# A change to a kernel

A Trainium2 kernel in raw Bass. Each change is traced through the code before it is run; then its result is given, and at the end why.

## The inputs

From the reference program:

~~~python
D_MODEL = 1024
BATCH = 1
SEQ = 512
DEPTH = 1
CHUNK = 64
Q_BLOCK = 128
N_MEM = 256
MIX_WIDTH = D_MODEL
FOX_WIDTH = MIX_WIDTH // 2
HGRN_WIDTH = MIX_WIDTH - FOX_WIDTH
FOX_HEAD_DIM = 64
FOX_HEADS = FOX_WIDTH // FOX_HEAD_DIM
HGRN_KEY_DIM = 128
HGRN_HEADS = HGRN_WIDTH // HGRN_KEY_DIM
HGRN_VAL_DIM = HGRN_WIDTH // HGRN_HEADS
X_HEADS = 4
X_HEAD_DIM = D_MODEL // X_HEADS
D_FF = 4 * D_MODEL
EPS = 1e-6
SPLITS = (FOX_WIDTH, FOX_WIDTH, FOX_WIDTH, FOX_HEADS, HGRN_WIDTH, HGRN_WIDTH, HGRN_WIDTH, HGRN_WIDTH)
IN_COLS = sum(SPLITS)
CONV_CH = D_MODEL
CONV_K = 31
D_INNER = 2 * D_MODEL
HEAD_DIM = 64
N_HEADS = D_INNER // HEAD_DIM
N_GROUPS = 8
HEADS_PER_GROUP = N_HEADS // N_GROUPS
D_STATE = 128
SSM_CONV_K = 4
XBC_CH = D_INNER + 2 * N_GROUPS * D_STATE
FFN_HIDDEN = ((8 * D_MODEL // 3 + 255) // 256) * 256
RMS_EPS = 1e-6
LN_EPS = 1e-5
OFF_Z = 2 * CONV_CH
OFF_XBC = OFF_Z + D_INNER
OFF_DT = OFF_XBC + XBC_CH
OFF_GATE = OFF_DT + N_HEADS
def setup_inputs(seed=0):
    out = dict(first_inputs(seed))
    for name, value in second_inputs(seed + 1).items():
        if name != "x":
            out[name + "_2"] = value
    return out
def setup_inputs(seed=0):
    import zlib
    import numpy as np
    out = dict(_drawn_inputs(seed))
    spreads = {}
    factors = {'hgrn_lb_logits': 7.492,
     'hgrn_norm_g': 4.696,
     'norm_x_g': 8.0,
     'norm_mem_g': 8.0,
     'gate_b_2': 8.0,
     'glu_b_2': 5.726,
     'conv_dw_b_2': 3.191,
     'conv_ln_b_2': 6.3,
     'conv_pw_b_2': 3.911,
     'ssm_conv_b_2': 2.914,
     'norm_ff_g': 8.0}
    for name, (base, spread) in spreads.items():
        noise = np.random.default_rng([zlib.crc32(name.encode()), seed]).standard_normal(out[name].shape)
        drawn = base * np.exp(spread * noise) if base else spread * noise
        out[name] = jnp.asarray(drawn.astype(out[name].dtype))
    for name, factor in factors.items():
        out[name] = (out[name] * factor).astype(out[name].dtype)
    return out
~~~

## The kernel

This version passes the check below. Parts that the changes do not touch are left out, as marked.

~~~python
from contextlib import ExitStack
import concourse.bass as bass
from concourse import mybir
import numpy as np
P = 128
S = 512
D = 1024
KT = D // P
TT = S // P
NMEM = 256
MT = NMEM // P
EPS = 1e-6
# ... lines 13 to 15 left out
HG = 4
# ... lines 17 to 26 left out
NSH = GROUPS * HPG
FF2 = 2816
F2T = FF2 // P
CHUNK2 = [8, 8, 6]
STRIP = KT * P
# ... lines 32 to 39 left out
def stream():
    at, out = {}, []
    def add(name, items):
        at[name] = len(out)
# ... lines 44 to 73 left out
AT, STREAM = stream()
NS = len(STREAM)
# ... lines 76 to 91 left out
def constants():
# ... lines 93 to 106 left out
    c[:, COFF["eps"]:COFF["eps"] + 3] = [[EPS, LN_EPS, EPS * EPS]]
# ... lines 108 to 118 left out
def strips_done(fills, lead=0):
    done, k = {-1: list(range(lead // KT))}, lead
    for s, n in enumerate(fills):
        done[s] = list(range(k // KT, (k + n) // KT))
        k += n
    return done
FOX_DONE = strips_done([n for f in FILLS for n in f])
MEM_DONE = strips_done(MEM_FILLS, sum(MEM_LEAD.values()))
DIRECT = list(range(4)) + [AT["mem"] + m for m in range(0, 2 * KT, 2)]
# ... lines 128 to 133 stand in the diff
def lows(j):
    return sum(n % 4 == j % 4 for n in range(j + 1) if n not in SUBBED)
def direct_turn(j):
    return sum(d % 4 == j % 4 for d in DIRECT if d <= j)
def block_kernel(nc, xT, memT, weights, weights6, vectors, consts, scratch, spill, outT):
    with ExitStack() as ctx:
        def sb(name, shape, dt=F32):
            return ctx.enter_context(nc.sbuf_tensor(name, shape, dt))
        sems = {}
        def sem(name):
            if name not in sems:
                sems[name] = ctx.enter_context(nc.semaphore(name))
            return sems[name]
# ... lines 147 to 149 left out
        NRAW = 2
        raw = [sb(f"raw{s}", [P, STRIP]) for s in range(NRAW)]
        wh = [sb(f"wh{s}", [P, STRIP], F32R) for s in range(4)]
        with ExitStack() as low_views:
            wl = [low_views.enter_context(nc.sbuf_tensor(f"wl{s}", [P, STRIP], F32R)) for s in range(4)]
# ... lines 155 to 161 left out
        ssum = sb("ssum", [P, S])
        std = sb("std", [P, S])
        sq = sb("sq", [P, 2, S])
        xt = sb("xt", [P, 2, S])
        small = sb("small", [P, 256])
        with nc.sbuf_tensor("arena_r", [P, ARENA], F32R) as arena_r:
            pass
        arena = sb("arena", [P, ARENA])
        with nc.sbuf_tensor("XBh", [P, KT * S], F32R) as xbh, nc.sbuf_tensor("XBl", [P, KT * S], F32R) as xbl:
            XB = (xbh, xbl)
        early = sb("early", [P, 2 * KT * S])
# ... lines 173 to 182 left out
        bank = [ctx.enter_context(nc.psum_tensor(f"bank{s}", [P, S], F32)) for s in range(4)]
        work = [ctx.enter_context(nc.psum_tensor(f"work{s}", [P, S], F32)) for s in range(4)]
        def V(name, t=0, n=1):
            return vec[:, VOFF[name] + t:VOFF[name] + t + n]
        def C(name, t=0):
            return cst[:, COFF[name] + t * P:COFF[name] + (t + 1) * P]
        ones, ident, tri = C("ones"), C("ident"), C("tri")
        reset = cst[:, COFF["reset"]:COFF["reset"] + S]
        def tile(a, n, w=S):
            if isinstance(n, int):
                return a[:, n * S:n * S + w]
            return a[:, bass.ds(n * S, w)]
        def blocks(a):
            return a.rearrange("p (a b) -> p a b", b=P)
        at = [0]
# ... lines 198 to 203 left out
        at = [0]
# ... lines 205 to 211 left out
        at = [r1]
        memk = carve(arena, at, KT * NMEM)
        at = [r1 + 2 * HG * S]
        memv = carve(arena, at, MT, D)
        at = [0]
        xqf, xP = carve(arena, at, KT * S), carve(arena, at, 4, NMEM)
        at = [r1 + HG * S]
# ... lines 219 to 221 left out
        at = [0]
# ... lines 223 to 234 left out
        gates = [lev[:, 0:S], lev[:, S:2 * S], acs, rstd[:, :], zs2[:, 0, 0, :], zs2[:, 0, 1, :],
                 xt[:, 0, :], xt[:, 1, :]]
        fsq, fsum = Mm, cbm
        dts, cols = carve(arena, at, TT, NSH), carve(arena, at, TT, NSH)
        at = [r5]
        acc = carve(arena, at, KT * S)
        mu, rs2 = carve(arena, at, S), carve(arena, at, S)
# ... lines 242 to 248 left out
        s_gq, s_gg, s_nr = small[:, 228:236], small[:, 236:244], small[:, 244:248]
        dl = small[:, 68 + 3 * NSH:68 + 5 * NSH].rearrange("p (c h) -> p c h", c=2)
        raw_ready = [sem(f"raw_ready{s}") for s in range(NRAW)]
        raw_free, strip_done = [sem(f"raw_free{s}") for s in range(NRAW)], sem("strip_done")
        w_lo = [sem(f"w_lo{s}") for s in range(4)]
        w_in, w_rounded, w_sub = {s: sem(f"w_in{s}") for s in range(4)}, sem("w_rounded"), sem("w_sub")
        bank_free = [sem(f"bank_free{s}") for s in range(4)]
        wk_done = [sem(f"wk_done{s}") for s in range(4)]
        wk_free = [sem(f"wk_free{s}") for s in range(4)]
        x_ready, h_upd, sq_done, ssum_rdy = sem("x_ready"), sem("h_upd"), sem("sq_done"), sem("ssum_rdy")
        loaded, const_rdy, hi_done = sem("loaded"), sem("const_rdy"), sem("hi_done")
        HI = {n: KT * k for k, n in enumerate(["in", "mem", "w_out", "xo", "pre", "conv", "mix", "ffn"])}
        XN, SQN, NORM = {}, {}, {}
        nx = nsq = nn = 0
        for name, tiles, sqs, norms in [
            ("in", KT, KT, 1), ("mem", KT, 0, 1), ("rec", 4, 0, 0), ("fox", 4, 0, 0), ("w_out", KT, KT, 1),
# ... lines 265 to 271 stand in the diff
        uses, used = {}, [0] * 4
        def wait_full(eng, key):
            b, n = uses[key]
            eng.wait_ge(wk_done[b], n + 1)
            return work[b]
        def free(ins, key):
            ins.then_inc(wk_free[uses[key][0]], 1)
        def wait_read(eng, key):
            b, n = uses[key]
            eng.wait_ge(wk_free[b], n + 1)
        block = ctx.enter_context(nc.Block())
        @block.tensor
        def _(pe):
            mm, turn = nc.tensor.matmul, nc.tensor.transpose
            def low_ready(j, i=None, per=4):
                if j in SUBBED:
                    pe.wait_ge(w_sub, SUBBED.index(j) + 1)
                else:
                    pe.wait_ge(w_lo[j % 4], val(16 * lows(j), i, 4 * per))
            def strip(j, X, kts=range(KT), xn=None, i=None, per=4, w=S):
                s = j % 4
                low_ready(j, i, per)
                if j >= 4 or i is not None:
                    pe.wait_ge(bank_free[s], val(j // 4, i, per // 4))
                for n, k in enumerate(kts):
                    if xn is not None:
                        pe.wait_ge(x_ready, val(xn[n] + 1, i, KT))
                    hi, lo = wh[s][:, k * P:(k + 1) * P], wl[s][:, k * P:(k + 1) * P]
                    mm(bank[s][:, 0:w], hi, tile(X[0], k, w), start=(n == 0), stop=False)
                    mm(bank[s][:, 0:w], hi, tile(X[1], k, w), start=False, stop=False)
                    last = mm(bank[s][:, 0:w], lo, tile(X[0], k, w), start=False, stop=(n == len(kts) - 1))
                last.then_inc(strip_done, 1)
            def strip_part(j, X, kts, first=False, last=False, xn=None):
                b = j % 4
                if first:
                    low_ready(j)
                    pe.wait_ge(bank_free[b], j // 4)
                for n, k in enumerate(kts):
                    if xn is not None:
                        pe.wait_ge(x_ready, xn[k] + 1)
                    hi, lo = wh[b][:, k * P:(k + 1) * P], wl[b][:, k * P:(k + 1) * P]
                    mm(bank[b][:, :], hi, tile(X[0], k), start=(first and n == 0), stop=False)
                    mm(bank[b][:, :], hi, tile(X[1], k), start=False, stop=False)
                    ins = mm(bank[b][:, :], lo, tile(X[0], k), start=False, stop=(last and n == len(kts) - 1))
                if last:
                    ins.then_inc(strip_done, 1)
            def strips_abreast(j, count, X, xn):
                for n in range(j, j + count):
                    low_ready(n)
                    pe.wait_ge(bank_free[n % 4], n // 4)
                for k in range(KT):
                    pe.wait_ge(x_ready, xn[k] + 1)
                    for s in [n % 4 for n in range(j, j + count)]:
                        hi, lo = wh[s][:, k * P:(k + 1) * P], wl[s][:, k * P:(k + 1) * P]
# ... lines 326 to 328 left out
                        if k == KT - 1:
                            last.then_inc(strip_done, 1)
            def tiles_from(name, n=KT):
                return [XN[name] + k for k in range(n)]
            def work_bank(key, b):
                uses[key] = (b, used[b])
                if used[b]:
                    pe.wait_ge(wk_free[b], used[b])
                used[b] += 1
                return work[b]
            def norm(k, b=3):
                w = work_bank(("norm", k), b)
                pe.wait_ge(ssum_rdy, k + 1)
                mm(w[:, :], ones, ssum[:, :], start=True, stop=True).then_inc(wk_done[b], 1)
            def norm_cols(k, done=None, total=None, between=None):
                w = work_bank(("norm", k), 3)
                pe.wait_ge(ssum_rdy, k + 1)
                parts = [(total or ssum)] + ([] if done is None else [sq[:, 1, :]])
                for n, part in enumerate(parts):
                    if n:
                        if between:
                            between()
                        pe.wait_ge(sq_done, done)
                    for c in range(TT):
                        last = mm(w[:, c:c + 1], part[:, c * P:(c + 1) * P], ones[:, 0:1], start=(n + c == 0),
                                  stop=(n == len(parts) - 1 and c == TT - 1))
                last.then_inc(wk_done[3], 1)
            def norm_spread(k, n, b=2):
                w = work_bank(("spread", k), b)
                pe.wait_ge(sem("n_rr"), n)
                for c in range(TT):
                    last = mm(w[:, c * P:(c + 1) * P], s_nr[:, c:c + 1].broadcast_to([P, P]), ident, start=True, stop=True)
                last.then_inc(wk_done[b], 1)
            def turn_tile(key, b, src, n=TT):
# ... lines 363 to 365 left out
                last.then_inc(wk_done[b], 1)
# ... lines 367 to 369 left out
            def thin_strip(j):
                s = j % 4
                pe.wait_ge(sem("thin"), 1)
                pe.wait_ge(bank_free[s], j // 4)
# ... lines 374 to 389 left out
            def fill(name, n, xn=None, w=S):
                for _ in range(n):
# ... lines 392 to 400 left out
                    hi, lo = wh[b][:, k * P:(k + 1) * P], wl[b][:, k * P:(k + 1) * P]
# ... lines 402 to 548 left out
            def x_out(k):
# ... lines 550 to 555 left out
                for c in range(MT):
                    hi, lo = [v[:, c, k * P:(k + 1) * P] for v in (memvh, memvl)]
# ... lines 558 to 574 left out
                    turn_tile(("xt", u - 1), 2, xP[:, (u - 1) % 4, :], MT)
# ... lines 576 to 611 left out
            def last_rows():
                w = work_bank("aend", 3)
                wait_read(pe, "dacs")
                mm(w[:, 0:3 * NSH], ident[:, P - 1:P].broadcast_to([P, P]), cols[:, 0:3, :].rearrange("p c h -> p (c h)"),
                   start=True, stop=True).then_inc(wk_done[3], 1)
            def group_turns(g):
# ... lines 618 to 626 left out
                last.then_inc(wk_done[3], 1)
                turn_tile(("x", g, 1), 1, x[1])
            def group_states(g):
                wait_read(pe, ("b", g))
                pe.wait_ge(sem("g_xde"), g + 1)
                for q in range(2):
# ... lines 633 to 636 left out
                    last.then_inc(wk_done[q], 1)
            def pair_out(g, q):
# ... lines 639 to 652 left out
                last.then_inc(wk_done[q], 1)
            def group_sums(g):
# ... lines 655 to 658 left out
                last.then_inc(wk_done[3], 1)
            def group_spread(g):
# ... lines 661 to 665 left out
                last.then_inc(wk_done[3], 1)
# ... lines 667 to 694 left out
            for n in range(KT):
                strip(AT["ssmout1"] + n, XB, xn=tiles_from("y1") if n == 0 else None)
                if n == 2:
                    norm(NORM["conv"])
                if n == 6:
                    norm(NORM["conv"] + 1)
            for n in range(KT):
                strip(AT["gconv"] + n, XA)
            for n in range(KT):
                strip(AT["pw"] + n, XB, xn=tiles_from("conv") if n == 0 else None)
            for n in range(KT):
                strip(AT["w_out2"] + n, XA, xn=tiles_from("mix") if n == 0 else None)
                if n == 0:
                    norm_spread(NORM["pre"], 2, 1)
            norm_cols(NORM["post"], SQN["post"] + KT)
            norm_spread(NORM["post"], 3)
            for c, nt in enumerate(CHUNK2):
                if c == 0:
                    strips_abreast(AT["gu0"], 3, XA, tiles_from("ffn"))
                    strip_part(AT["gu0"] + 3, XA, range(2), first=True)
                    norm_cols(NORM["ffn"])
                    strip_part(AT["gu0"] + 3, XA, range(2, 5))
                    norm_spread(NORM["ffn"], 4)
                    strip_part(AT["gu0"] + 3, XA, range(5, KT), last=True)
                    for n in range(4, 2 * nt):
                        strip(AT["gu0"] + n, XA)
                else:
# ... lines 722 to 744 stand in the diff
                sp.dma_start(wraw[j][:, :], weights[j]).then_inc(w_in[j], 16)
            def load_input(q):
                sp.dma_start(h[:, q * 2 * S:(q + 1) * 2 * S], xT[:, q * 2 * S:(q + 1) * 2 * S])\
                    .then_inc(sem(f"h_in{q}"), 16)
            sp.dma_start(vec[:, :], vectors).then_inc(sem("vec_loaded"), 16)
            load_first(0)
            load_input(0)
            load_input(1)
            load_first(1)
# ... lines 754 to 756 left out
            sp.dma_start(cst[:, :], consts).then_inc(loaded, 16)
            load_first(3)
            def load(j):
                a = staged_before(j)
                if a > 1:
                    sp.wait_ge(raw_free[a % 2], a // 2)
                w = weights[j] if j < NS_FULL else weights6[j - NS_FULL]
                sp.dma_start(raw[a % 2][:, 0:w.shape[1]], w).then_inc(raw_ready[a % 2], 16)
            def load_direct(j):
                sp.wait_ge(strip_done, j - 3)
                sp.dma_start(wraw[j % 4][:, :], weights[j]).then_inc(w_in[j % 4], 16)
# ... lines 768 to 774 left out
                load_direct(d)
            for j in range(n, first):
                load(j)
            a = staged_before(first)
            with sp.Fori(0, (NS_FULL - first) // 2) as i:
                for u in range(2):
                    sp.wait_ge(raw_free[u], i + a // 2)
                    sp.dma_start(raw[u][:, :], weights[bass.ds(i * 2 + (first + u), 1), :, :].rearrange("a p n -> (a p) n"))\
                        .then_inc(raw_ready[u], 16)
# ... lines 784 to 790 stand in the diff
                else:
# ... lines 792 to 797 stand in the diff
                w = weights[j] if j < NS_FULL else weights6[j - NS_FULL]
                a = staged_before(j)
                pool.wait_ge(raw_free[a % 2], a // 2 + 1)
                pool.dma_start(wl[j % 4][:, 0:w.shape[1]], w, accum_op=ALU.add).then_inc(w_lo[j % 4], 16)
# ... lines 802 to 807 stand in the diff
            ROUND_AT = {(AT["mem"] - 1 if d == AT["mem"] + 2 else d - 2): d for d in DIRECT[4:]}
            def high(j, i=None, per=4):
                a = staged_before(j)
                act.wait_ge(raw_ready[a % 2], val(16 * (a // 2 + 1), i, 8 * per))
                if j in LOCAL:
                    act_(wh[j % 4][:, :], raw[a % 2][:, :], ACT.Copy).then_inc(w_rounded, 1)
                    return
                act_(wh[j % 4][:, :], raw[a % 2][:, :], ACT.Copy)
                act_(wl[j % 4][:, :], raw[a % 2][:, :], ACT.Copy, scale=-1.0).then_inc(raw_free[a % 2], 1)
            def round_direct(j):
                act.wait_ge(w_in[j % 4], 16 * direct_turn(j))
                act_(wh[j % 4][:, :], wraw[j % 4][:, :], ACT.Copy).then_inc(w_rounded, 1)
            def step(j, i=None, per=4, last=False):
                if j + 4 < NS and not last and j + 4 not in DIRECT:
                    act.wait_ge(strip_done, val(j + 1, i, per))
# ... lines 823 to 825 left out
            def square(src, t, k, w=S):
                act.wait_ge(h_upd, k + 1)
                act_(sq[:, t % 2, 0:w], src, ACT.Square).then_inc(sq_done, 1)
            def high_tile(src, g, t, k, w=S):
                act.wait_ge(h_upd, k + 1)
                act_(tile(XA[0], t, w), src, ACT.Identity, scale=g).then_inc(hi_done, 1)
                act_(sq[:, t % 2, 0:w], src, ACT.Square).then_inc(sq_done, 1)
            def root(k, b=3, scale=1.0 / D, eps=EPS, dst=std, w=S):
                ps = wait_full(act, ("norm", k))
                free(act_(dst[:, 0:w], ps[:, 0:w], ACT.Sqrt, bias=eps_ap(eps), scale=scale), ("norm", k))
            def root_cols(k, eps=EPS):
                ps = wait_full(act, ("norm", k))
                free(act_(s_nr, ps[:, 0:TT], ACT.Sqrt, bias=eps_ap(eps), scale=1.0 / D), ("norm", k))
            def root_table():
                act_(s_tmp[:, 24:25], s_tmp[:, 24:25], ACT.Sqrt)
            def eps_ap(e):
                return cst[:, COFF["eps"] + EPS_AT[e]:COFF["eps"] + EPS_AT[e] + 1]
            def in_high(t):
                if t % 2 == 0:
                    act.wait_ge(sem(f"h_in{t // 2}"), 16)
                act_(tile(XA[0], t), tile(h, t), ACT.Identity, scale=V("mix_g", t)).then_inc(hi_done, 1)
# ... lines 847 to 855 left out
            for half in range(2):
                for t in range(4 * half, 4 * half + 4):
                    act_(in_sq[t], tile(h, t), ACT.Square).then_inc(sq_done, 1)
# ... lines 859 to 861 left out
            act_(neg_bf[:, :], C("neg"), ACT.Copy).then_inc(const_rdy, 1)
# ... lines 863 to 874 left out
            for n in range(3 * HG + 1):
                step(AT["hgrn"] + n)
                t = n % 4
                if n < 4:
                    act.wait_ge(sem("hg_raw"), n + 1)
                    act_(tile(hb, t), tile(hkk, t), ACT.Sigmoid)
                    act_(tile(hkk, t), tile(hkk, t), ACT.Sigmoid, scale=-1.0).then_inc(sem("hg_sig"), 1)
# ... lines 882 to 884 left out
                elif n == 8:
                    act.wait_ge(sem("f_abs"), 1)
                    act_(fa[0:FH, :], fa[0:FH, :], ACT.Exp, scale=-1.0).then_inc(sem("f_exp"), 1)
# ... lines 888 to 1068 left out
            act.wait_ge(sem("n_rr"), 1)
# ... lines 1070 to 1092 left out
            def spread(n):
# ... lines 1094 to 1096 left out
                    .then_inc(sem("spread"), 16)
            def leave(ins, j):
                ins.then_inc(bank_free[j % 4], 1)
            def group_in(g, k):
                j = AT["ssd", g, k]
                late = (g, k) in SPREAD_FIRST
# ... lines 1103 to 1134 left out
            def exps(g, q):
                n, hd = 2 * g + q, 4 * g + 2 * q
                act.wait_ge(sem("spread"), 16 * (n + 1))
                for hh in range(2):
                    for c in range(TT):
                        act_(Mm[:, hh, c * P:(c + 1) * P], Ab[:, hh, c * P:(c + 1) * P], ACT.Relu, scale=-1.0,
                             bias=cols[:, c, hd + hh:hd + hh + 1])
# ... lines 1142 to 1149 left out
            def y_square(g, q):
                act.wait_ge(sem("g_y"), 2 * g + q + 1)
                ins = act_(sq[:, q, :], zs2[:, g % 2, q, :], ACT.Square)
# ... lines 1153 to 1167 left out
            for g in range(-1, GROUPS):
                for k in range(6):
# ... lines 1170 to 1176 left out
                    if g + 1 < GROUPS:
                        group_in(g + 1, k)
                        for t in OUT0_AT.get((g + 1, k), []):
                            j = AT["out0", t]
                            step(j)
                            act.wait_ge(strip_done, j + 1)
# ... lines 1183 to 1207 left out
            act.dma_start(acc.rearrange("p (a b) -> p a b", a=KT), spill).then_inc(sem("acc_in"), 16)
# ... lines 1209 to 1212 left out
            for n in range(KT):
                step(AT["ssmout1"] + n)
                if n == 2:
                    ps = wait_full(act, ("norm", NORM["conv"]))
# ... lines 1217 to 1225 left out
            for t in range(KT):
                if t % 4 == 0:
                    step(AT["gconv"] + t // 4)
                act.wait_ge(strip_done, AT["ssmout1"] + KT)
# ... lines 1230 to 1234 left out
            for t in range(KT):
                step(AT["pw"] + t)
                act.wait_ge(sem("mixed"), t + 1)
                act_(tile(XA[0], t), tile(acc, t), ACT.Copy).then_inc(hi_done, 1)
            for n in range(KT):
# ... lines 1240 to 1244 left out
                act.wait_ge(strip_done, j + 1)
                if n == 0:
                    act.wait_ge(x_ready, XN["mix"] + KT)
                act.wait_ge(h_upd, SQN["post"] + n + 1)
                act_(sq[:, n % 2, :], bank[j % 4][:, :], ACT.Square).then_inc(sq_done, 1)
                leave(act_(cv(n), bank[j % 4][:, :], ACT.Copy), j)
            act.drain().then_inc(sem("post_in"), 1)
            root_cols(NORM["post"])
            step(AT["w_out2"] + KT - 1)
            for n in range(KT):
                act.wait_ge(h_upd, SQN["ffn"] + n + 1)
                act_(tile(XA[0], n), tile(h, n), ACT.Identity, scale=V("ffn_g", n)).then_inc(hi_done, 1)
                act_(tile(acc, n), tile(h, n), ACT.Square).then_inc(sq_done, 1)
            for n in range(2):
                step(AT["gu0"] + n)
            root_cols(NORM["ffn"])
            def act_gate(c, k, u, i=None):
                if i is not None or c or u > 1:
                    step(AT[f"gu{c}"] + u, i)
                if u % 2 == 0:
                    n = (0 if i is None else i * 2) + (k + u // 2 + 1)
                    act.wait_ge(sem("ff_g"), n)
                    act_(sq[:, u // 2 % 2, :], xt[:, u // 2 % 2, :], ACT.Sigmoid).then_inc(sem("ff_s"), 1)
            k = 0
            for c, nt in enumerate(CHUNK2):
                turns = nt // 2
                if c == 0:
                    for u in range(2 * nt):
                        act_gate(0, 0, u)
                else:
                    with act.Fori(0, turns) as i:
                        for u in range(4):
# ... lines 1277 to 1292 stand in the diff
            TTop, STT, TS = nc.vector.tensor_tensor, nc.vector.scalar_tensor_tensor, nc.vector.tensor_scalar
            copy = nc.vector.tensor_copy
            def taken(j, i=None, per=4):
                dve.wait_ge(strip_done, val(j + 1, i, per))
                return bank[j % 4]
            def leave(ins, j):
                ins.then_inc(bank_free[j % 4], 1)
            def sub_direct(j):
                if j in DIRECT:
                    dve.wait_ge(w_rounded, SUBBED.index(j) + 1)
                    TTop(wl[j % 4][:, :], wraw[j % 4][:, :], wh[j % 4][:, :].bitcast(F32), ALU.subtract).then_inc(w_sub, 1)
            def sub_local(j):
                if j in LOCAL:
                    a = staged_before(j)
                    dve.wait_ge(w_rounded, SUBBED.index(j) + 1)
                    TTop(wl[j % 4][:, :], raw[a % 2][:, :], wh[j % 4][:, :].bitcast(F32), ALU.subtract).then_inc(w_sub, 1)
# ... lines 1309 to 1313 left out
            def sum_square(t, k, w=S):
                dve.wait_ge(sq_done, k + 1)
                if t == 0:
                    copy(ssum[:, 0:w], sq[:, 0, 0:w])
                else:
                    TTop(ssum[:, 0:w], ssum[:, 0:w], sq[:, t % 2, 0:w], ALU.add)
                dve.drain()
# ... lines 1321 to 1325 left out
            def invert(k, dst, w=S):
                dve.drain().then_inc(ssum_rdy, 1)
                wait_read(dve, ("norm", k))
                nc.vector.reciprocal(dst[:, 0:w], std[:, 0:w])
                dve.drain()
            def cols_recip(k):
                wait_read(dve, ("norm", k))
                nc.vector.reciprocal(s_nr, s_nr)
                dve.drain().then_inc(sem("n_rr"), 1)
            def residual(n, name, j, g=None, sums=True):
                ps = taken(j)
                leave(TTop(tile(h, n), tile(h, n), ps[:, :], ALU.add), j)
                dve.drain().then_inc(h_upd, 1)
# ... lines 1339 to 1348 left out
            def in_sum(t):
                dve.wait_ge(sq_done, SQN["in"] + t + 1)
# ... lines 1351 to 1368 left out
            dve.drain().then_inc(h_upd, KT)
            dve.drain().then_inc(ssum_rdy, 1)
# ... lines 1371 to 1377 left out
            wait_read(dve, ("norm", NORM["in"]))
            nc.vector.reciprocal(rstd[:, :], std[:, :])
            dve.drain()
            def fox_in(n):
# ... lines 1382 to 1384 left out
                if name == "fv":
                    dve.wait_ge(wk_done[2] if t >= 2 else wk_done[t % 2], uses[("fv", t - 2) if t >= 2 else ("gi", t + 2)][1] + 1)
# ... lines 1387 to 1460 left out
            def nearest(t, l):
                half = 1 << (l - 1)
                def halves(a, k):
                    return a.rearrange("p (n c) -> p n c", c=2 * half)[:, :, k * half:(k + 1) * half]
# ... lines 1465 to 1506 left out
            for n in range(3 * HG + 1):
# ... lines 1508 to 1543 left out
                elif n == 6:
                    thin = AT["hgrn"] + n + 2
                    dve.wait_ge(w_lo[thin % 4], 16 * lows(thin))
                    hi, lo = [a[thin % 4].rearrange("p (k n) -> p k n", k=KT) for a in (wh, wl)]
# ... lines 1548 to 1761 left out
            for t in range(KT):
                ins = STT(xt[:, t % 2, :], tile(h, t), s_gg[:, t:t + 1], r[:, :], ALU.mult, ALU.mult)
# ... lines 1764 to 1855 left out
            def states(g, q):
                ps = wait_full(dve, ("st", g, q))
                copy(Ss[:, 0, :], ps[:, 0:P])
                for c in (1, 2):
                    dve.drain()
                    for hh in range(2):
                        hd = 4 * g + 2 * q + hh
                        ins = STT(Ss[:, c, hh * 64:(hh + 1) * 64], Ss[:, c - 1, hh * 64:(hh + 1) * 64],
# ... lines 1864 to 1883 left out
            def group_out(g):
                ps = wait_full(dve, ("gr", g))
                for q in range(2):
                    z = zs2[:, g % 2, q, :]
                    ins = STT(z, z, V("ssm_g", 2 * g + q), ps[:, :], ALU.mult, ALU.mult)
# ... lines 1889 to 1955 left out
            wait_read(dve, ("norm", NORM["conv"]))
            for n in range(KT):
                TTop(cv(n), cv(n), mu, ALU.subtract)
                dve.drain().then_inc(h_upd, 1)
# ... lines 1960 to 1964 left out
            dve.drain().then_inc(ssum_rdy, 1)
            out1(6)
            wait_read(dve, ("norm", NORM["conv"] + 1))
# ... lines 1968 to 1973 left out
            for n in range(KT):
                dve.wait_ge(hi_done, HI["conv"] + n + 1)
                TTop(tile(XB[1], n), cv(n), tile(XB[0], n).bitcast(F32), ALU.subtract).then_inc(x_ready, 1)
            dve.wait_ge(sem("gates_s"), 2)
            def mix_low(n):
                dve.wait_ge(hi_done, HI["mix"] + n + 1)
                TTop(tile(XA[1], n), tile(acc, n), tile(XA[0], n).bitcast(F32), ALU.subtract).then_inc(x_ready, 1)
# ... lines 1981 to 1990 left out
            def scale_residual(n):
                r = wait_full(dve, ("spread", NORM["pre"]))
                ins = STT(tile(h, n), tile(h, n), V("final_g", n), r[:, :], ALU.mult, ALU.mult)
                if n == KT - 1:
                    free(ins, ("spread", NORM["pre"]))
            for n in range(KT):
                dve.drain().then_inc(h_upd, 1)
# ... lines 1998 to 2000 left out
            dve.drain().then_inc(ssum_rdy, 1)
# ... lines 2002 to 2008 left out
            r = wait_full(dve, ("spread", NORM["post"]))
            for n in range(KT + 1):
                if n < KT:
                    ins = STT(xt[:, n % 2, :], cv(n), V("post_g", n), r[:, :], ALU.mult, ALU.mult)
                    if n == KT - 1:
                        free(ins, ("spread", NORM["post"]))
                if n:
                    TTop(tile(h, n - 1), tile(h, n - 1), xt[:, (n - 1) % 2, :], ALU.add)
                    dve.drain().then_inc(h_upd, 1)
# ... lines 2018 to 2022 left out
            dve.wait_ge(sq_done, SQN["ffn"] + KT)
# ... lines 2024 to 2027 left out
            dve.drain().then_inc(ssum_rdy, 1)
            sub_local(AT["gu0"] + 4)
            cols_recip(NORM["ffn"])
            sub_local(AT["gu0"] + 5)
            r = wait_full(dve, ("spread", NORM["ffn"]))
            free(copy(rstd[:, :], r[:, :]), ("spread", NORM["ffn"]))
            dve.drain()
            k = 0
            for c, nt in enumerate(CHUNK2):
                def gated(u, i):
                    j, x = AT[f"gu{c}"] + u, xt[:, u // 2, :]
                    ps = taken(j, i)
                    leave(TTop(x, ps[:, :], rstd[:, :], ALU.mult), j)
                    dve.drain().then_inc(sem("ff_g"), 1)
                    dve.wait_ge(sem("ff_s"), i * 2 + (k + u // 2 + 1))
                    TTop(x, x, sq[:, u // 2, :], ALU.mult)
# ... lines 2044 to 2046 left out
                    ps = taken(j + 1, i)
                    leave(TTop(x, x, ps[:, :], ALU.mult), j + 1)
                    dve.drain()
                    split(x, XB, i * 2 + u // 2)
                    dve.drain()
                if c == 0:
                    for i in range(nt // 2):
                        for u in (0, 2):
                            gated(u, i)
                            if (i, u) == (0, 0):
                                sub_local(AT["gu0"] + 6)
                else:
                    with dve.Fori(0, nt // 2) as i:
# ... lines 2060 to 2066 stand in the diff
                        leave(copy(tile(acc, n), ps[:, :]), j)
                        continue
# ... lines 2069 to 2089 stand in the diff
def by_features(a):
    t, f = a.shape
    return np.ascontiguousarray(a.T.reshape(f // P, P, t).transpose(1, 0, 2).reshape(P, -1))
def strip_of(w, n, k0=0, kn=KT):
    part = w[k0 * P:(k0 + kn) * P, n * P:(n + 1) * P]
    if part.shape[1] < P:
        part = np.pad(part, ((0, 0), (0, P - part.shape[1])))
    return part.reshape(kn, P, P).transpose(1, 0, 2).reshape(P, kn * P)
def columns(v):
# ... lines 2099 to 2101 left out
def lay_out(x):
# ... lines 2103 to 2106 left out
    part = {n: w_in[:, o[i]:o[i + 1]] for i, n in enumerate(["fq", "fk", "fv", "ff", "gq", "gf", "gi", "gg"])}
    o = np.cumsum([0, D, D, 2 * D, 2 * D, D, D, NSH, D, D])
    part |= {n: w_in2[:, o[i]:o[i + 1]] for i, n in
             enumerate(["val", "glu", "z", "xs", "bm", "cm", "dt", "gconv", "gssm"])}
    part |= {"memk": wkv[:, :D], "memv": wkv[:, D:], "w_out": g["w_out"][0], "xq": g["w_xq"][0], "xo": g["w_xo"][0],
             "w1": g["w1"][0], "w2": g["w2"][0], "ssmout": g["ssm_out_w_2"][0], "pw": g["conv_pw_w_2"][0],
             "w_out2": g["w_out_2"][0], "gate": gu[:, :FF2], "up": gu[:, FF2:], "down": g["w_down_2"][0]}
    full = np.stack([strip_of(part[s[0]], s[1], KT * (s[2] if len(s) > 2 else 0)) for s in STREAM[:NS_FULL]])
    six = np.stack([strip_of(part[s[0]], s[1], KT * s[2], CHUNK2[2]) for s in STREAM[NS_FULL:]])
    lb = g["hgrn_lb_logits"]
    taps = lambda w: w.reshape(w.shape[0], -1, P).transpose(2, 1, 0).reshape(P, -1)
    cols = {"mix_g": g["norm_mix_g"], "mem_g": g["norm_mem_g"], "x_g": g["norm_x_g"], "ff_g": g["norm_ff_g"],
# ... lines 2119 to 2124 left out
    cols = {k: columns(v) for k, v in cols.items()}
# ... lines 2126 to 2143 left out
~~~

## The check

Each version is built for the chip and then run in the instruction-level simulator with its race detector on. The run must end, and the outputs must be finite and agree with the reference within bounds. A version can fail by a data race, a semaphore race, a deadlock, NaN or inf, wrong values, a read of memory that it has not written, or a refusal by the build. The simulator fills memory that was never written with NaN and refuses most reads of bytes that still belong to an earlier tile.

## Change 1, to the kernel above

~~~diff
--- before.py
+++ after.py
@@ -128,6 +128,7 @@
 SPREAD_FIRST = [(g, k) for g in range(1, GROUPS) for k in (2, 5) if (g, k) not in ((5, 5), (6, 2))]
 LOCAL = [AT["xo"] + n for n in range(4, 8)] + [AT["gu0"] + n for n in range(4, 7)]
 BY_PE = 5
+HALVED, HALF = 3, S // 2
 SUBBED = sorted(DIRECT + LOCAL)
 def staged_before(j):
     return j - sum(d < j for d in DIRECT)
@@ -265,7 +266,7 @@
             ("xattn", KT, 0, 0), ("xo", KT, KT, 1), ("hid", 4 * KT, 0, 0), ("final", 0, KT, 1),
             ("pre", KT, 0, 1), ("y0", KT, 0, 0), ("y1", KT, 0, 0), ("conv", KT, KT, 2),
             ("mix", KT, 0, 0), ("post", 0, KT, 1), ("ffn", KT, KT, 1),
-            ("g0", KT, 0, 0), ("g1", KT, 0, 0), ("g2", CHUNK2[2], 0, 0), ("ffpost", 0, KT, 1),
+            ("g0", KT, 0, 0), ("g1", KT, 0, 0), ("g2", CHUNK2[2], 0, 0), ("ffpost", 0, KT + HALVED, 2),
         ]:
             XN[name], SQN[name], NORM[name] = nx, nsq, nn
             nx, nsq, nn = nx + tiles, nsq + sqs, nn + norms
@@ -722,23 +723,61 @@
                     with pe.Fori(0, nt // 2) as i:
                         for u in range(4):
                             strip(AT[f"gu{c}"] + u, XA, i=i)
-                for n in range(KT):
+                for n in range(KT - (HALVED if c == 2 else 0)):
                     strip(AT[f"down{c}"] + n, XB, kts=range(nt), xn=tiles_from(f"g{c}", nt) if n == 0 else None)
+            def half_strip(j, part, amid=None):
+                b, t0 = j % 4, part * HALF
+                if part == 0:
+                    low_ready(j)
+                    pe.wait_ge(bank_free[b], j // 4)
+                out = bank[b][:, t0:t0 + HALF]
+                for k in range(CHUNK2[2]):
+                    hi, lo = wh[b][:, k * P:(k + 1) * P], wl[b][:, k * P:(k + 1) * P]
+                    mm(out, hi, tile(XB[0], k)[:, t0:t0 + HALF], start=(k == 0), stop=False)
+                    mm(out, hi, tile(XB[1], k)[:, t0:t0 + HALF], start=False, stop=False)
+                    last = mm(out, lo, tile(XB[0], k)[:, t0:t0 + HALF], start=False, stop=(k == CHUNK2[2] - 1))
+                    if k == 3 and amid:
+                        amid()
+                last.then_inc(strip_done if part else sem("half_done"), 1)
+            def half_norm(part, between=None):
+                w, t0 = work_bank(("norm", NORM["ffpost"] + part), 3), part * HALF
+                done = SQN["ffpost"] + KT + part * HALVED
+                pe.wait_ge(ssum_rdy, NORM["ffpost"] + part + 1)
+                for n, summed in enumerate((ssum, sq[:, 1, :])):
+                    if n:
+                        if between:
+                            between()
+                        pe.wait_ge(sq_done, done)
+                    for c in range(TT // 2):
+                        last = mm(w[:, c:c + 1], summed[:, t0 + c * P:t0 + (c + 1) * P], ones[:, 0:1],
+                                  start=(n + c == 0), stop=(n == 1 and c == TT // 2 - 1))
+                last.then_inc(wk_done[3], 1)
+            def half_spread(part):
+                w = work_bank(("spread", NORM["ffpost"] + part), 2)
+                pe.wait_ge(sem("n_rr"), 5 + part)
+                for c in range(TT // 2):
+                    at = part * TT // 2 + c
+                    last = mm(w[:, c * P:(c + 1) * P], s_nr[:, at:at + 1].broadcast_to([P, P]), ident, start=True, stop=True)
+                last.then_inc(wk_done[2], 1)
+            for part in range(2):
+                for n in range(KT - HALVED, KT):
+                    amid = {(1, KT - 3): lambda: half_norm(0), (1, KT - 2): lambda: half_spread(0)}.get((part, n))
+                    half_strip(AT["down2"] + n, part, amid)
             sums = [work[0], work[1], bank[0], bank[1], bank[2]]
             def old_residual(n):
                 if n > 1:
                     pe.wait_ge(bank_free[n - 2], sum(j % 4 == n - 2 for j in range(NS)))
                 elif used[n]:
                     pe.wait_ge(wk_free[n], used[n])
-                mm(sums[n][:, :], ident, tile(h, n), start=True, stop=False)
-            norm_cols(NORM["ffpost"], SQN["ffpost"] + KT, between=lambda: old_residual(0))
+                mm(sums[n][:, 0:HALF], ident, tile(h, n)[:, HALF:], start=True, stop=False)
+            half_norm(1, between=lambda: old_residual(0))
             old_residual(1)
-            norm_spread(NORM["ffpost"], 5)
+            half_spread(1)
             for n in range(BY_PE):
                 if n > 1:
                     old_residual(n)
                 pe.wait_ge(sem("out_x"), n + 1)
-                mm(sums[n][:, :], ident, tile(acc, n), start=False, stop=True).then_inc(sem("out_sum"), 1)
+                mm(sums[n][:, 0:HALF], ident, tile(acc, n)[:, HALF:], start=False, stop=True).then_inc(sem("out_sum"), 1)
         @block.sync
         def _(sp):
             def load_first(j):
@@ -784,7 +823,7 @@
             for j in range(NS_FULL, NS):
                 load(j)
             def store(n):
-                sp.dma_start(outT[:, n * S:(n + 1) * S], tile(h, n)).then_inc(sem("stored"), 16)
+                sp.dma_start(outT[:, n * S + HALF:(n + 1) * S], tile(h, n)[:, HALF:]).then_inc(sem("stored"), 16)
             for n in (0, 1, 2, 5, 3, 6, 4, 7):
                 if n < BY_PE:
                     sp.wait_ge(sem("result_pe"), n + 1)
@@ -792,6 +831,7 @@
                     sp.wait_ge(sem("result"), n - BY_PE + 1)
                 store(n)
             sp.wait_ge(sem("stored"), 16 * KT)
+            sp.wait_ge(sem("half_stored"), 32)
         @block.gpsimd
         def _(pool):
             def low(j):
@@ -802,6 +842,14 @@
             for j in range(NS):
                 if j not in SUBBED:
                     low(j)
+            def halves(a, q):
+                return a[:, :].rearrange("p (n s) -> p n s", s=S)[:, 4 * q:4 * q + 4, 0:HALF]
+            for q in range(2):
+                pool.wait_ge(sem("half_x"), 4 * q + 4)
+                pool.dma_start(halves(h, q), halves(acc, q), accum_op=ALU.add).then_inc(sem("half_sum"), 16)
+            for q in range(2):
+                pool.wait_ge(sem("half_sum"), 32)
+                pool.dma_start(halves(outT, q), halves(h, q)).then_inc(sem("half_stored"), 16)
         @block.scalar
         def _(act):
             act_ = nc.scalar.activation
@@ -1277,16 +1325,29 @@
                             act_gate(c, k, u, i)
                 k += nt
                 for n in range(KT):
-                    if c == 2 and n == KT - 1:
-                        root_table()
                     step(AT[f"down{c}"] + n)
-                    if c == 2:
+                    if c == 2 and n < KT - HALVED:
                         square(tile(acc, n), n, SQN["ffpost"] + n)
-            root_cols(NORM["ffpost"])
+            def half_square(n, part):
+                cols = slice(part * HALF, (part + 1) * HALF)
+                act.wait_ge(h_upd, SQN["ffpost"] + n + part * HALVED + 1)
+                act_(sq[:, n % 2, cols], tile(acc, n)[:, cols], ACT.Square).then_inc(sq_done, 1)
+            def half_root(part):
+                ps = wait_full(act, ("norm", NORM["ffpost"] + part))
+                free(act_(s_nr[:, 2 * part:2 * part + 2], ps[:, 0:TT // 2], ACT.Sqrt, bias=eps_ap(EPS), scale=1.0 / D),
+                     ("norm", NORM["ffpost"] + part))
+            for n in range(KT - HALVED, KT):
+                half_square(n, 0)
+                if n == KT - 2:
+                    root_table()
+            half_root(0)
+            for n in range(KT - HALVED, KT):
+                half_square(n, 1)
+            half_root(1)
             sums = [work[0], work[1], bank[0], bank[1], bank[2]]
             for n in range(BY_PE):
                 act.wait_ge(sem("out_sum"), n + 1)
-                act_(tile(h, n), sums[n][:, :], ACT.Copy)
+                act_(tile(h, n)[:, HALF:], sums[n][:, 0:HALF], ACT.Copy)
                 act.drain().then_inc(sem("result_pe"), 1)
         @block.vector
         def _(dve):
@@ -2060,7 +2121,7 @@
                         for u in (0, 2):
                             gated(u, i)
                 k += nt
-                for n in range(KT):
+                for n in range(KT - (HALVED if c == 2 else 0)):
                     j = AT[f"down{c}"] + n
                     ps = taken(j)
                     if c == 0:
@@ -2069,21 +2130,64 @@
                     leave(TTop(tile(acc, n), tile(acc, n), ps[:, :], ALU.add), j)
                     if c == 2:
                         dve.drain().then_inc(h_upd, 1)
-                        if n < KT - 1:
-                            sum_square(n, SQN["ffpost"] + n)
-                            if n == KT - 2:
-                                dve.drain().then_inc(ssum_rdy, 1)
-                dve.drain()
-            cols_recip(NORM["ffpost"])
-            r = wait_full(dve, ("spread", NORM["ffpost"]))
+                        sum_square(n, SQN["ffpost"] + n)
+                dve.drain()
+            def early(n):
+                return tile(acc, n)[:, 0:HALF]
+            def late(n):
+                return tile(acc, n)[:, HALF:]
+            def half_taken(n, part):
+                j = AT["down2"] + n
+                if part:
+                    leave(TTop(late(n), late(n), taken(j)[:, HALF:], ALU.add), j)
+                else:
+                    dve.wait_ge(sem("half_done"), n - (KT - HALVED) + 1)
+                    TTop(early(n), early(n), bank[j % 4][:, 0:HALF], ALU.add)
+                dve.drain().then_inc(h_upd, 1)
+            def half_sum(n, part):
+                cols = slice(part * HALF, (part + 1) * HALF)
+                dve.wait_ge(sq_done, SQN["ffpost"] + n + part * HALVED + 1)
+                TTop(ssum[:, cols], ssum[:, cols], sq[:, n % 2, cols], ALU.add)
+                dve.drain()
+            def half_recip(part):
+                wait_read(dve, ("norm", NORM["ffpost"] + part))
+                nc.vector.reciprocal(s_nr[:, 2 * part:2 * part + 2], s_nr[:, 2 * part:2 * part + 2])
+                dve.drain().then_inc(sem("n_rr"), 1)
+            def scale_early(tiles):
+                r = wait_full(dve, ("spread", NORM["ffpost"]))
+                for n in tiles:
+                    ins = STT(early(n), early(n), V("ffpost_g", n), r[:, 0:HALF], ALU.mult, ALU.mult)
+                    if n == KT - 1:
+                        free(ins, ("spread", NORM["ffpost"]))
+                    if n % 4 == 3:
+                        dve.drain().then_inc(sem("half_x"), 4)
+            a, b, c = range(KT - HALVED, KT)
+            half_taken(a, 0)
+            half_sum(a, 0)
+            half_taken(b, 0)
+            half_sum(b, 0)
+            dve.drain().then_inc(ssum_rdy, 1)
+            half_taken(c, 0)
+            half_recip(0)
+            half_taken(a, 1)
+            half_sum(a, 1)
+            half_taken(b, 1)
+            scale_early(range(2))
+            half_sum(b, 1)
+            dve.drain().then_inc(ssum_rdy, 1)
+            scale_early(range(2, 4))
+            half_taken(c, 1)
+            scale_early(range(4, KT))
+            half_recip(1)
+            r = wait_full(dve, ("spread", NORM["ffpost"] + 1))
             for n in range(BY_PE):
-                STT(tile(acc, n), tile(acc, n), V("ffpost_g", n), r[:, :], ALU.mult, ALU.mult)
+                STT(late(n), late(n), V("ffpost_g", n), r[:, 0:HALF], ALU.mult, ALU.mult)
                 dve.drain().then_inc(sem("out_x"), 1)
             for n in range(BY_PE, KT + 1):
                 if n < KT:
-                    STT(xt[:, n % 2, :], tile(acc, n), V("ffpost_g", n), r[:, :], ALU.mult, ALU.mult)
+                    STT(xt[:, n % 2, 0:HALF], late(n), V("ffpost_g", n), r[:, 0:HALF], ALU.mult, ALU.mult)
                 if n > BY_PE:
-                    TTop(tile(h, n - 1), tile(h, n - 1), xt[:, (n - 1) % 2, :], ALU.add)
+                    TTop(tile(h, n - 1)[:, HALF:], tile(h, n - 1)[:, HALF:], xt[:, (n - 1) % 2, 0:HALF], ALU.add)
                     dve.drain().then_inc(sem("result"), 1)
                 else:
                     dve.drain()
~~~

### Trace

1. The hunks in order:
   - `HALVED, HALF = 3, S // 2`, so 3 and 256.
   - The "ffpost" entry goes from 8 squares and 1 norm to 11 squares and 2 norms.
   - PE: down2 strips 5, 6 and 7 are computed in two column halves, with half norms in work[3] and half spreads in work[2]. The PE sums cover late columns only.
   - SP: stores late columns and waits on `half_stored`.
   - Pool: accumulating DMAs from acc to h for early columns, then stores.
   - ACT: half squares, half roots, and late-only copies.
   - DVE: half adds, half sums, half reciprocals, early scaling, and a late-only tail.
   - New semaphores: `half_done`, `half_x`, `half_sum`, `half_stored`.

2. Table entry. "ffpost" is last and adds no tiles, so no earlier index moves. Let Q = SQN["ffpost"] and N = NORM["ffpost"].

3. h_upd.
   - DVE raises it to Q+1..Q+5 for n = 0..4. `half_taken` then gives (5,0) Q+6, (6,0) Q+7, (7,0) Q+8, (5,1) Q+9, (6,1) Q+10 and (7,1) Q+11.
   - ACT waits for `SQN["ffpost"] + n + part * HALVED + 1`: 6, 7, 8, then 9, 10, 11. These match in value and order.

4. sq_done. ACT produces Q+1..Q+11 in that order.
   - `half_sum` waits for 6, 7, 9 and 10.
   - `half_norm` uses `done = SQN["ffpost"] + KT + part * HALVED`, which is Q+8 and Q+11: exactly the n=7 squares, which sit in slot 1, the slot read by `sq[:, 1, :]`.

5. Can a square overwrite an unread slot?
   - (5,0) writes slot 1 early after h_upd Q+6, which follows `sum_square(3)`. (6,0) writes slot 0 after `sum_square(4)`.
   - (7,0) writes slot 1 early after Q+8, issued after `half_sum(a, 0)` and its drain.
   - (5,1) writes slot 1 late and PE reads slot 1 early, so the bytes are disjoint.
   - (7,1) waits for Q+11, after `half_sum(a, 1)`. Closed.

6. ssum. Columns 0:256 receive n = 0..6 before `ssum_rdy` reaches N+1. Later `half_sum(.,1)` touches only 256:512, so PE reading 0:256 is undisturbed. The second increment gives N+2, which `half_norm(1)` awaits. The n=7 square comes through PE in both halves, so each sum has eight terms.

7. Half norm arithmetic. c = 0, 1 writes columns 0 and 1. The start flag is set only for n+c = 0. Column 1's bits were cleared by that start, so its first write overwrites; the Trainium skill's PSUM page gives this rule. The n=1 pass adds. The root writes `s_nr[:, 2 * part:2 * part + 2]`, and `at = part * TT // 2 + c` gives 0, 1 and then 2, 3. Spread part 1 writes r columns 0:256, and the tail reads `r[:, 0:HALF]` against late data. This agrees.

8. Work bank reuse. `half_norm(1)` waits for the free made by `half_root(0)`. `half_spread(1)` waits for the free at n = 7 in `scale_early(range(4, KT))`, which DVE issues before `half_recip(1)`. n_rr was 4 and becomes 5 and 6, matching `5 + part`. Keys N and N+1 are distinct and are entered while the tensor block is traced.

9. Cycle hunt.
   - PE in part 1, n=5, after k=3, waits for ssum_rdy N+1. That needs half_done 2 and squares (5,0) and (6,0), already possible. It then waits for Q+8, which needs half_done 3, signalled before part 1.
   - ACT roots, DVE inverts, and PE finishes strip 5. PE at n=6 waits for n_rr 5, which DVE gives before `half_taken(a, 1)`.
   - `scale_early(range(2))` needs spread 0, issued in the middle of strip 6; DVE has just taken strip 6.
   - `half_norm(1)` has `old_residual(0)` between, which needs only earlier frees. No cycle.

10. Strip counters and weights. Part 1 increments strip_done once per strip in order, so `taken(j)` still waits j+1. `leave` occurs only in part 1, once per strip, so the totals in `old_residual` for banks 0..2 still hold. The steps for n = 4..7 load nothing because `j + 4 < NS` fails, so the wh/wl slots of strips 5..7 survive both parts.

11. PSUM halves sharing a bank. Part 1's `start=(k == 0)` clears the bank's bits but not its data, and the early group is already complete, so the early values survive. Can PE write the late half while DVE reads the early half?
    - Strip 6: part 1 follows `half_norm(0)`, which waits for ssum_rdy after `half_taken(b, 0)`. Ordered.
    - Strip 7: part 1 follows `half_spread(0)`, which waits for n_rr 5 after `half_taken(c, 0)`. Ordered.
    - Strip 5: the first twelve part 1 matmuls come before any such wait. `half_taken(a, 0)` reads columns 0:256 of that bank after half_done 1. The only bank waits between are for strips 2 and 3. This pair is unordered, though the bytes are disjoint.

12. The distance for strip 5. Between half_done 1 and part 1 of strip 5, PE runs 36 matmuls of 256 columns, about 3.9 us at the warm rate of roughly 109 ns each. DVE has at most the strip 4 add, its square and sum, and one 256-column add, about 3 us from strip 4's end, while PE needs about 5.8 us from there. The engines should not be in that bank together. The Trainium skill's PSUM page describes the collision as simultaneous access to one bank and quadrant, with ordering by bank as the safe rule. A check by bank ordering alone would object; a check by bytes or by time would not. This remains the main risk.

13. Early path.
    - half_x gets 4 after n=3 and 4 more after n=7, each from a drain. Pool waits for 4 and 8.
    - The DMAs read acc early tiles that DVE no longer writes, and add into h early. DVE, PE and ACT now touch only late columns of h.
    - Earlier ACT reads of h precede through the sq_done waits DVE made.
    - Both stores wait for `half_sum` 32, the full total of both DMAs, so a mixed count cannot pass it. Each run is 1 KiB; adding in a DMA from the Pool queue is legal by the skill's DMA page, and both sides are F32.

14. scale_early in place. ACT's reads of acc early 0..7 are complete before: `half_recip(0)` waits for the free from `half_root(0)`, behind square (7,0). Late columns of acc 0..4 are scaled after the spread of part 1. xt alternates slots with a drain between write and read.

15. Output coverage. Pool stores columns 0:256 of all eight tiles, SP stores 256:512, and `half_stored` 32 is awaited. PE sums use `[:, 0:HALF]`, and ACT copies to `tile(h, n)[:, HALF:]`. Complete.

16. Names. `def early(n)` in the vector block makes `early` local there, while an outer buffer has that name. No printed vector line uses the buffer; the omitted lines decide, and nothing shown fails. `at` and `cols` are rebound only inside small functions. The rebinding of `c` follows its last printed loop use.

17. Weighing. Counts, slots, arithmetic and coverage agree. The riskiest access is PE writing the late half of strip 5's bank beside DVE's early read: bytes disjoint, separated by 36 matmuls but by no semaphore. The writes to strips 6 and 7 are closed by `pe.wait_ge(ssum_rdy, ...)` and `pe.wait_ge(sem("n_rr"), 5 + part)`. The forecast is a pass, with a bank conflict as the likeliest alternative.

Verdict before the run: it passes the check (chance of passing: 73 in 100).

### Result

The version failed with a data race.

~~~text
PsumBankConflict: PSUM bank conflict (core 0): PE WRITE(bank3) and the earlier DVE READ(bank3) both use PSUM bank 3, partitions 0-31, and nothing orders them: the earlier instruction is DVE instruction #1679 and engine PE is only synchronized with DVE instructions through #1675.
Prior Instruction I-15872 : DVE TensorTensor wait:S[half_done]>=1 out=[dt.float32@arena_set+6896:[[15616, 128], [1, 256]]] in=[dt.float32@arena_set+6896:[[15616, 128], [1, 256]], dt.float32@bank3_set:[[512, 128], [1, 256]]] op=AluOpType.add 
Current Instruction I-8665 :  PE Matmult out=[dt.float32@bank3_set+256:[[512, 128], [1, 256]]] in=[dt.float32r@XBh_set+256:[[4096, 128], [1, 256]], dt.float32r@wh3_set:[[1024, 128], [1, 128]]] start_tensor_calc=True stop_tensor_calc=False tile_size=(128, 128) tile_position=(0, 0) 
~~~

## Trying a fix

Step 11 found this. Matmul I-8665 starts part 1 of strip 5 in bank3's columns 256:512. `half_taken(a, 0)`, DVE instruction #1679, reads columns 0:256 there after `half_done` 1. PE is synchronized only through #1675, and the time argued in step 12 is no ordering.

~~~diff
--- before.py
+++ after.py
@@ -731,4 +731,6 @@
                     low_ready(j)
                     pe.wait_ge(bank_free[b], j // 4)
+                else:
+                    pe.wait_ge(h_upd, SQN["ffpost"] + j - AT["down2"] + 1)
                 out = bank[b][:, t0:t0 + HALF]
                 for k in range(CHUNK2[2]):
~~~

For strips 5, 6 and 7, part 1 now waits for `h_upd` Q+6, Q+7 and Q+8, each raised by the drain after the early read of that bank. Those reads need only `half_done` 1 to 3 and earlier squares, all available before part 1, so no cycle appears. DVE alone raises `h_upd` in order, and no total changes. The remaining risk is a fault that this one hid in the Pool DMAs or the late tail. Chance of passing: 87 in 100.

The patched version passed the check.

The run confirms that a wait on `h_upd` before part 1 orders the reported pair and that no other finding follows; the patched version was not run on a chip. It cures the fault. PE may no longer open part 1 of strip 5 while DVE's early add is pending. The waits for strips 6 and 7 repeat order that step 11 had already found. The frees and their totals stay as they were.

## Why change 1 failed

Step 11 and the first try have the pair right. The rule that decides it is that PSUM is guarded by bank and quadrant, not by columns; it comes from the PSUM page of the Trainium skill and from the check's own message.

Before the change, `strip` filled the bank as one group. DVE read it after `strip_done`, and `leave` raised `bank_free`, for which the bank's next writer waits. The early read has no `leave`, and part 1 had no wait of its own.

On trn2 a TensorE write beside a VectorE read in one bank × quadrant raises `PSUM_COLLISION`, disjoint columns included. Here 36 matmuls lie between, so an actual overlap depends on DVE's lag; not run.

The trace in hindsight. Step 11 found the exact pair and called it "unordered, though the bytes are disjoint". Step 12 then dismissed it: "The engines should not be in that bank together." Elapsed time was taken for order, and the check for one that might compare bytes or time. The printed `if part == 0:` and the part 0 read without `leave` showed the missing wait.

The 109 ns per matmul was also borrowed from the warm-rate formula measured on bf16, while these operands are `float32r`. The count of 36 matmuls is right.

Step 17 repeated the error by ranking separation "by no semaphore" as a pass. Step 10's totals hold in the patched version too, which adds a wait on `h_upd` and no free.

To carry over. When a PSUM result is split into column halves so that one engine reads a half while PE later writes the other, look for a semaphore path from that read to the first matmul of the second half. Disjoint columns and a long run of intervening matmuls are not an order. The same holds for any two engines that access one bank × quadrant, whichever of them comes first.
